# A change to a kernel

A Trainium2 kernel in Tile for eight cores. Each change is traced through the code before it is run; then its result is given, and at the end why.

## The inputs

From the reference program:

~~~python
D_MODEL = 1024
BATCH = 1
SEQ = 512
DEPTH = 2
CHUNK = 64
N_META = 16
N_MIXERS = 2
ATTN_WINDOW = 128
WINDOW_CHUNKS = ATTN_WINDOW // CHUNK
HEAD_DIM = 64
N_Q_HEADS = D_MODEL // HEAD_DIM
N_KV_HEADS = N_Q_HEADS // 4
GQA_GROUP = N_Q_HEADS // N_KV_HEADS
Q_DIM = N_Q_HEADS * HEAD_DIM
KV_DIM = N_KV_HEADS * HEAD_DIM
QKV_DIM = Q_DIM + 2 * KV_DIM
GLA_HEADS = 4
GLA_KEY_DIM = D_MODEL // 2
GLA_VAL_DIM = D_MODEL
GLA_DK = GLA_KEY_DIM // GLA_HEADS
GLA_DV = GLA_VAL_DIM // GLA_HEADS
GLA_GATE_RANK = 16
GLA_TAU = 16.0
GLA_IN_DIM = 2 * GLA_KEY_DIM + 2 * GLA_VAL_DIM + GLA_GATE_RANK
N_GROUPS = 4
EXPERTS_PER_GROUP = 4
N_EXPERTS = N_GROUPS * EXPERTS_PER_GROUP
TOP_K = 2
D_EXPERT = D_MODEL // 4
DEEPNORM_ALPHA = (2 * DEPTH) ** 0.25
DEEPNORM_BETA = (8 * DEPTH) ** -0.25
LN_EPS = 1e-5
RMS_EPS = 1e-6
N_ATTN_LAYERS = (DEPTH + 1) // 2
N_GLA_LAYERS = DEPTH // 2
kernel_name = "hybrid_swa_sink_gla_hier_moe_deepnorm"
_drawn_inputs = setup_float32
def setup_float32(seed: int = 0) -> dict:
    key = jax.random.key(0)
    ks = jax.random.split(key, 24)
    def w(k, shape, fan_in, gain=1.0):
        return jax.random.normal(k, shape, jnp.float32) * (fan_in ** -0.5) * gain
    na, ng = N_ATTN_LAYERS, N_GLA_LAYERS
    return {
        'x': jax.random.normal(ks[0], (BATCH, SEQ, D_MODEL), jnp.float32),
        'meta_tokens': jax.random.normal(ks[1], (N_META, D_MODEL), jnp.float32),
        'attn_w_in': w(ks[2], (na, D_MODEL, QKV_DIM), D_MODEL),
        'attn_sinks': 0.5 * jax.random.normal(ks[3], (na, N_Q_HEADS), jnp.float32),
        'attn_w_out': w(ks[4], (na, Q_DIM, D_MODEL), Q_DIM, DEEPNORM_BETA),
        'gla_w_in': w(ks[5], (ng, D_MODEL, GLA_IN_DIM), D_MODEL),
        'gla_w_gate_up': w(ks[6], (ng, GLA_GATE_RANK, GLA_KEY_DIM), GLA_GATE_RANK),
        'gla_b_gate': 0.1 * jax.random.normal(ks[7], (ng, GLA_KEY_DIM), jnp.float32),
        'gla_norm_g': 1.0 + 0.02 * jax.random.normal(ks[8], (ng, GLA_VAL_DIM), jnp.float32),
        'gla_w_out': w(ks[9], (ng, GLA_VAL_DIM, D_MODEL), GLA_VAL_DIM, DEEPNORM_BETA),
        'moe_w_group': w(ks[10], (DEPTH, D_MODEL, N_GROUPS), D_MODEL),
        'moe_b_group': 0.01 * jax.random.normal(ks[11], (DEPTH, N_GROUPS), jnp.float32),
        'moe_w_router': w(ks[12], (DEPTH, N_GROUPS, D_MODEL, EXPERTS_PER_GROUP), D_MODEL),
        'moe_b_router': 0.01 * jax.random.normal(ks[13], (DEPTH, N_GROUPS, EXPERTS_PER_GROUP), jnp.float32),
        'moe_w_gate': w(ks[14], (DEPTH, N_EXPERTS, D_MODEL, D_EXPERT), D_MODEL),
        'moe_w_up': w(ks[15], (DEPTH, N_EXPERTS, D_MODEL, D_EXPERT), D_MODEL),
        'moe_w_down': w(ks[16], (DEPTH, N_EXPERTS, D_EXPERT, D_MODEL), D_EXPERT, DEEPNORM_BETA),
        'ln_g': 1.0 + 0.02 * jax.random.normal(ks[17], (DEPTH, 2, D_MODEL), jnp.float32),
        'ln_b': 0.02 * jax.random.normal(ks[18], (DEPTH, 2, D_MODEL), jnp.float32),
    }
def setup_float32(seed=0):
    import zlib
    import numpy as np
    out = dict(_drawn_inputs(seed))
    spreads = {}
    factors = {'attn_sinks': 6.341,
     'gla_b_gate': 4.829,
     'gla_norm_g': 8.0,
     'moe_b_group': 5.502,
     'moe_b_router': 8.0}
    for name, (base, spread) in spreads.items():
        noise = np.random.default_rng([zlib.crc32(name.encode()), seed]).standard_normal(out[name].shape)
        drawn = base * np.exp(spread * noise) if base else spread * noise
        out[name] = __import__('jax').numpy.asarray(drawn.astype(out[name].dtype))
    for name, factor in factors.items():
        out[name] = (out[name] * factor).astype(out[name].dtype)
    return out
def setup_inputs():
    return {k: jnp.asarray(v).astype(jnp.bfloat16) for k, v in setup_float32(0).items()}
~~~

## The kernel

This version passes the check below. Parts that the changes do not touch are left out, as marked.

~~~python
import ml_dtypes
import numpy as np
import concourse.bass as bass
from concourse import mybir
F32 = mybir.dt.float32
BF16 = mybir.dt.bfloat16
AF = mybir.ActivationFunctionType
ALU = mybir.AluOpType
AX = mybir.AxisListType
GROUPS = [list(range(8))]
D = 1024
KT = 8
T = 80
NM = 16
C = 20
ALPHA = 4.0 ** 0.25
LN_EPS = 1e-5
RMS_EPS = 1e-6
def input_shard_spec():
    return {}
def _tables():
    own = np.arange(8)[:, None] * 64 + NM + np.arange(64)[None, :]
# ... lines 23 to 38 left out
def kernel(tc, ins, outs):
# ... lines 40 to 45 left out
    with (
        tc.tile_pool(name="wts", bufs=1) as wp,
        tc.tile_pool(name="act", bufs=1) as ap,
        tc.tile_pool(name="ps", bufs=5, space=bass.MemoryType.PSUM) as pp,
        tc.tile_pool(name="psm", bufs=1, space=bass.MemoryType.PSUM) as pm,
        tc.tile_pool(name="psw", bufs=1, space=bass.MemoryType.PSUM) as pw,
        tc.manual_schedule(),
    ):
        def bank(shape, dt=F32):
            return pp.tile(shape, dt, name="bk", tag="bk")
        def mbank(n):
            return pm.tile([T, 512], F32, name="mx", tag=f"mx{n}")
        sync = nc.sync.dma_start
        def run(dense):
            def cols(src, lo, n, name, tag=None):
                w = wp.tile([128, KT, n], BF16, name=name, tag=tag or name)
                sync(out=w[:], in_=src[:, lo:lo + n].rearrange("(k p) n -> p k n", p=128))
                return w
            warm_in = ap.tile([128, 512], BF16, name="warm_in")
            nc.vector.memset(warm_in[:], 0.0)
            warm_out = pw.tile([128, 512], F32, name="warm_out")
            def warm(n):
                for _ in range(n):
                    nc.tensor.matmul(warm_out[:], lhsT=warm_in[:, 0:128], rhs=warm_in[:], start=True, stop=True)
            awi = ins["attn_w_in"][0]
            xm = ap.tile([T, D], BF16, name="xm")
            xp = ap.tile([64, D], BF16, name="xp")
            dist = ap.tile([T, 144], F32, name="dist")
            m0 = ap.tile([128, 2], F32, name="m0")
            cstb = ap.tile([128, 3, 128], BF16, name="cstb")
            sinkb = ap.tile([T, 16], BF16, name="sinkb")
# ... lines 77 to 90 left out
            def load_rows(src, name):
                out = []
                for q in range(4):
                    w = wp.tile([128, 2, D], BF16, name=f"{name}{q}", tag=f"ao{q}")
                    d = sync(out=w[:], in_=src[q * 256:(q + 1) * 256, :].rearrange("(k p) n -> p k n", p=128))
                    out.append(w)
                    if q == 0:
                        first = d
                return out, first
            wAO, _ = load_rows(ins["attn_w_out"][0], "wAO")
            wr = ap.tile([128, 2, 5, 32], BF16, name="wr")
            g8 = ap.tile([128, 2, 2, 8], BF16, name="g8")
            brow = ap.tile([1, 2, 20], BF16, name="brow")
            rows = ap.tile([76, 128], BF16, name="rows")
# ... lines 105 to 116 left out
            ]
            lng_b = [None] * 4
            lnb_b = [None] * 4
            def load_ln(i, inst=None):
                g_ = ap.tile([T, D], BF16, name=f"lng{i}")
                b_ = ap.tile([T, D], BF16, name=f"lnb{i}")
                d = sync(out=g_[:], in_=ins["ln_g"][i // 2, i % 2:i % 2 + 1, :].to_broadcast([T, D]))
                if inst is not None:
                    after([d], inst)
                sync(out=b_[:], in_=ins["ln_b"][i // 2, i % 2:i % 2 + 1, :].to_broadcast([T, D]))
                lng_b[i] = g_
                lnb_b[i] = b_
            wg, wu, wd = {}, {}, {}
            def load_moe(i, inst=None):
# ... lines 131 to 133 left out
                for e in range(2):
                    ts = []
                    for j, (nm, kk) in enumerate((("moe_w_gate", KT), ("moe_w_up", KT), ("moe_w_down", 2))):
                        t = wp.tile([128, kk, 2048 // kk], BF16, name=f"m{i}{e}{j}", tag=f"{pre}{e * 3 + j}")
# ... lines 138 to 146 left out
            alI = ap.tile([128, 128], F32, name="alI")
            nc.gpsimd.tensor_scalar(out=alI[:], in0=cstb[:, 0, :], scalar1=ALPHA, scalar2=None, op0=ALU.mult)
            alH = ap.tile([128, 128], BF16, name="alH")
            nc.gpsimd.tensor_copy(alH[:], alI[:])
            alL = ap.tile([128, 128], BF16, name="alL")
            nc.gpsimd.tensor_tensor(out=alL[:], in0=alI[:], in1=alH[:], op=ALU.subtract)
            for j in (0, 1, 3, 4, 5, 6, 2):
                pool_loads[j]()
            cst = ap.tile([128, 3, 128], F32, name="cst")
            ident = cst[:, 0, :]
            iota1 = ap.tile([T, 16, C], F32, name="iota1")
            ones32 = ap.tile([128, 128], F32, name="ones32")
            onesb = ap.tile([128, 128], BF16, name="onesb")
            sink = ap.tile([T, 16], F32, name="sink")
            def exp_table():
                nc.scalar.preload_act_table_set("natural_log_exp_and_others")
            def silu_table():
                nc.scalar.preload_act_table(AF.Silu)
            eps = ap.tile([128, 2], F32, name="eps")
            nc.vector.memset(eps[:, 0:1], LN_EPS)
            nc.vector.memset(eps[:, 1:2], RMS_EPS)
            gW = ap.tile([128, 2, 5, 8, 4], F32, name="gW")
            rb = ap.tile([T, 2, 2, 20], F32, name="rb")
            lnT = ap.tile([128, 76], F32, name="lnT")
            bW = ap.tile([128, 2, 5, 8, 4], F32, name="bW")
            su = ap.tile([128, 2, 2, 20], F32, name="su")
            def setup_pool():
                nc.gpsimd.memset(ones32[:], 1.0)
                wv = wr[:].rearrange("p i s (k n) -> p i s k n", n=4)
                for i in range(2):
                    gb = g8[:, 0, i, None, :, None].to_broadcast([128, 5, 8, 4])
                    bb = g8[:, 1, i, None, :, None].to_broadcast([128, 5, 8, 4])
                    nc.gpsimd.tensor_tensor(out=gW[:, i], in0=wv[:, i], in1=gb, op=ALU.mult)
                    nc.gpsimd.tensor_tensor(out=bW[:, i], in0=wv[:, i], in1=bb, op=ALU.mult)
                nc.gpsimd.tensor_copy(cst[:], cstb[:])
                nc.gpsimd.memset(onesb[:], 1.0)
                nc.gpsimd.iota(iota1[:], pattern=[[0, 16], [1, C]], base=1, channel_multiplier=0, allow_small_or_imprecise_dtypes=True)
            def setup_dve(i):
                nc.vector.tensor_reduce(out=su[:, i, 0, :].rearrange("p (s n) -> p s n", n=4), in_=gW[:, i].rearrange("p s k n -> p s n k"), axis=AX.X, op=ALU.add)
                nc.vector.tensor_reduce(out=su[:, i, 1, :].rearrange("p (s n) -> p s n", n=4), in_=bW[:, i].rearrange("p s k n -> p s n k"), axis=AX.X, op=ALU.add)
                nc.vector.tensor_tensor(out=su[0:1, i, 1, :], in0=su[0:1, i, 1, :], in1=brow[:, i, :], op=ALU.add)
            def setup_pe(i):
                pb = bank([T, 40])
                nc.tensor.matmul(pb[:], lhsT=ones32[:, 0:T], rhs=su[:, i].rearrange("p c n -> p (c n)"), start=True, stop=True)
                nc.vector.tensor_copy(rb[:, i].rearrange("p c n -> p (c n)"), pb[:])
            def setup_lnT():
                pt = bank([128, 76], BF16)
                nc.tensor.transpose(pt[:], rows[:], identb[0:76, 0:76])
                nc.vector.tensor_copy(lnT[:], pt[:])
            def lg(idx, k):
                return lnT[:, idx * 8 + k:idx * 8 + k + 1]
            def lb(idx, k):
                return lnT[:, 32 + idx * 8 + k:33 + idx * 8 + k]
            def stats(mix):
                st = ap.tile([T, 2, 6], F32, name="ln_st")
                for n in range(2):
                    nc.vector.bn_stats(out=st[:, n, :], in_=mix[n][:])
                mv = ap.tile([T, 2], F32, name="ln_mv")
                nc.vector.bn_aggr(out=mv[:], in_=st[:])
                rs = ap.tile([T, 1], F32, name="ln_rs")
                return mv
            def rstd(mv):
                rs = ap.tile([T, 1], F32, name="ln_rs")
                nc.scalar.activation(out=rs[:], in_=mv[:, 1:2], func=AF.Ln, bias=eps[0:T, 0:1])
                nc.scalar.activation(out=rs[:], in_=rs[:], func=AF.Exp, scale=-0.5)
                return rs
            def neg_mean(mv, rs):
                nmr = ap.tile([T, 1], F32, name="ln_nmr")
                nc.vector.scalar_tensor_tensor(out=nmr[:], in0=mv[:, 0:1], scalar=-1.0, in1=rs[:], op0=ALU.mult, op1=ALU.mult)
                return nmr
            def copy_r(mix, order=(0, 1)):
                r = ap.tile([T, D], F32, name="ln_r")
                for n in order:
                    nc.scalar.copy(r[:, n * 512:(n + 1) * 512], mix[n][:])
                return r
            def xhat(r, mv, rs, nmr):
                x = ap.tile([T, D], BF16, name="xhb")
                nc.vector.tensor_scalar(out=x[:, 0:640], in0=r[:, 0:640], scalar1=mv[:, 0:1], scalar2=rs[:], op0=ALU.subtract, op1=ALU.mult)
                nc.scalar.activation(out=x[:, 640:1024], in_=r[:, 640:1024], func=AF.Identity, scale=rs[:], bias=nmr[:])
                return x
            def half(n):
                return slice(n * 512, (n + 1) * 512)
            def center(idx, src, dst, mv, n):
                nc.vector.scalar_tensor_tensor(out=dst[:, half(n)], in0=src, scalar=mv[:, 0:1], in1=lng_b[idx][:, half(n)], op0=ALU.subtract, op1=ALU.mult)
            def scale_add(idx, u, rs, out, s):
                nc.vector.scalar_tensor_tensor(out=out[:, s], in0=u[:, s], scalar=rs[:], in1=lnb_b[idx][:, s], op0=ALU.mult, op1=ALU.add)
            ovn = ap.tile([T, 16], F32, name="ovn")
            ovc = ap.tile([T, 2], F32, name="ovc")
            ovp = []
            opened = []
            ovi = ap.tile([1, 1], mybir.dt.int32, name="ovi")
            def residual(mix, h, n):
                if True:
                    nc.tensor.matmul(mix[n][:], lhsT=alI[0:T, 0:T], rhs=h[:, n * 512:(n + 1) * 512], start=True, stop=False)
            def combine_scale(mp, lgt, gm, t8, emf, sel):
                ngm = mp.tile([T, 2], F32, name="ngm")
                nc.vector.tensor_scalar_mul(ngm[:, 0:1], gm[:], -1.0)
                nc.vector.tensor_scalar_mul(ngm[:, 1:2], t8[:, 0:1], -1.0)
                eg = mp.tile([T, 4], F32, name="eg")
                gs = mp.tile([T, 1], F32, name="gs")
                nc.scalar.activation(out=eg[:], in_=lgt[:, 0:4], func=AF.Exp, bias=ngm[:, 0:1], accum_out=gs[:])
                ee = mp.tile([T, 16], F32, name="ee")
                nc.scalar.activation(out=ee[:], in_=emf, func=AF.Exp, bias=ngm[:, 1:2])
                e2 = mp.tile([T, 1], F32, name="e2")
                nc.scalar.activation(out=e2[:], in_=t8[:, 1:2], func=AF.Exp, bias=ngm[:, 1:2])
                silu_table()
                den = mp.tile([T, 1], F32, name="den")
                nc.vector.scalar_tensor_tensor(out=den[:], in0=e2[:], scalar=1.0, in1=gs[:], op0=ALU.add, op1=ALU.mult)
                nc.vector.reciprocal(den[:], den[:])
                wt = mp.tile([T, 16], F32, name="wt")
                nc.vector.scalar_tensor_tensor(out=wt[:], in0=ee[:], scalar=den[:], in1=sel[:], op0=ALU.mult, op1=ALU.mult)
                return wt
            def write_h1(idx, u, hout):
                nc.gpsimd.tensor_tensor(out=hout[:, 512:1024], in0=u[:, 512:1024], in1=lnb_b[idx][:, 512:1024], op=ALU.add)
            def every_expert(i, mp, xb, lgt, gm, t8, emf, sel, hout):
                wt = combine_scale(mp, lgt, gm, t8, emf, sel)
                nc.vector.tensor_scalar(out=wt[:], in0=wt[:], scalar1=1.0 / ALPHA, scalar2=None, op0=ALU.mult)
                po = bank([128, KT, T], BF16)
                for k in range(KT):
                    nc.tensor.transpose(po[:, k, :], xb[:, k * 128:(k + 1) * 128], identb[0:T, 0:T])
                xo = mp.tile([128, KT, T], BF16, name="xo")
                nc.vector.tensor_copy(xo[:], po[:])
                so = mp.tile([128, 2, T], F32, name="so")
                ho = mp.tile([128, 2, T], BF16, name="ho")
                with tc.For_i(0, 16, 1) as x:
                    ws = []
                    for j, (nm, kk) in enumerate((("moe_w_gate", KT), ("moe_w_up", KT), ("moe_w_down", 2))):
                        t = wp.tile([128, kk, 2048 // kk], BF16, name=f"o{i}{j}", tag=f"t{j}")
                        sync(out=t[:], in_=ins[nm][i, bass.ds(x, 1), :, :].rearrange("o (k p) f -> p (o k) f", p=128))
                        ws.append(t)
                    pgo = bank([128, 2, T])
                    puo = bank([128, 2, T])
                    for w, p in ((ws[0], pgo), (ws[1], puo)):
                        for ft in range(2):
                            for k in range(KT):
                                nc.tensor.matmul(p[:, ft, :], lhsT=w[:, k, ft * 128:(ft + 1) * 128], rhs=xo[:, k, :], start=(k == 0), stop=(k == KT - 1))
                    nc.scalar.activation(out=so[:], in_=pgo[:], func=AF.Silu)
                    nc.vector.tensor_tensor(out=ho[:], in0=so[:], in1=puo[:], op=ALU.mult)
                    for n in range(2):
                        py = bank([T, 512])
                        for ft in range(2):
                            nc.tensor.matmul(py[:], lhsT=ho[:, ft, :], rhs=ws[2][:, ft, half(n)], start=(ft == 0), stop=(ft == 1))
                        nc.vector.scalar_tensor_tensor(out=hout[:, half(n)], in0=py[:], scalar=wt[:, bass.ds(x, 1)], in1=hout[:, half(n)], op0=ALU.mult, op1=ALU.add)
                exp_table()
                if i == 0:
                    setup_dve(1)
                    setup_pe(1)
                    setup_lnT()
                    m = mark()
                    load_gla1(m)
                    gv0_half(1, m)
                    load_gla2(m)
                out = [mbank(0), mbank(1)]
                for n in range(2):
                    nc.tensor.matmul(out[n][:], lhsT=alI[0:T, 0:T], rhs=hout[:, half(n)], start=True, stop=True)
                return out
            def moe(i, mix, hout, after_dispatch, after_return, later=()):
                idx = 2 * i
                with tc.tile_pool(name=f"moe{i}", bufs=1, reuse_waits="tile") as mp:
                    r = copy_r(mix)
                    mv = stats(mix)
                    warm(2)
                    if i == 0:
                        setup_pe(0)
                    xt = mp.tile([128, KT, T], F32, name="xt")
                    u = mp.tile([T, D], F32, name="u")
                    rv = r[:].rearrange("t (p k) -> t p k", k=8)
                    for q in range(2):
                        pb = bank([128, 4, T])
                        for k in range(4):
                            nc.tensor.transpose(pb[:, k, :], rv[:, :, q * 4 + k], ident[0:T, 0:T])
                        if q == 1:
                            rs = rstd(mv)
                        nc.scalar.copy(xt[:, q * 4:q * 4 + 4, :], pb[:])
                    warm(2)
                    center(idx, r[:, 0:512], u, mv, 0)
                    pl = bank([T, 20])
                    for k in range(KT):
                        nc.tensor.matmul(pl[:].rearrange("p (s n) -> p s n", n=4), lhsT=xt[:, k, :], rhs=gW[:, i, :, k, :], start=(k == 0), stop=(k == KT - 1))
                    warm(5)
                    nmr = neg_mean(mv, rs)
                    nc.scalar.activation(out=u[:, 512:1024], in_=r[:, 512:1024], func=AF.Identity, scale=rs[:], bias=nmr[:])
                    xb = ap.tile([T, D], BF16, name="xhb")
                    nc.gpsimd.tensor_tensor(out=u[:, 512:1024], in0=u[:, 512:1024], in1=lng_b[idx][:, 512:1024], op=ALU.mult)
                    nc.gpsimd.tensor_tensor(out=xb[:, 512:1024], in0=u[:, 512:1024], in1=lnb_b[idx][:, 512:1024], op=ALU.add)
                    c1 = mp.tile([T, 20], F32, name="c1")
                    nc.vector.scalar_tensor_tensor(out=c1[:], in0=rb[:, i, 0, :], scalar=nmr[:], in1=rb[:, i, 1, :], op0=ALU.mult, op1=ALU.add)
                    scale_add(idx, u, rs, xb, half(0))
                    lgt = mp.tile([T, 20], F32, name="lgt")
                    nc.vector.scalar_tensor_tensor(out=lgt[:], in0=pl[:], scalar=rs[:], in1=c1[:], op0=ALU.mult, op1=ALU.add)
                    gm = mp.tile([T, 1], F32, name="gm")
                    nc.vector.tensor_reduce(out=gm[:], in_=lgt[:, 0:4], axis=AX.X, op=ALU.max)
                    pen = mp.tile([T, 4], F32, name="pen")
                    nc.vector.tensor_scalar(out=pen[:], in0=lgt[:, 0:4], scalar1=gm[:], scalar2=1.0, op0=ALU.is_ge, op1=ALU.subtract)
                    em = mp.tile([T, 4, 4], F32, name="em")
                    nc.vector.scalar_tensor_tensor(out=em[:], in0=pen[:, :, None].to_broadcast([T, 4, 4]), scalar=1e30, in1=lgt[:, 4:20].rearrange("p (g e) -> p g e", g=4), op0=ALU.mult, op1=ALU.add)
                    emf = em[:].rearrange("p g e -> p (g e)")
                    t8 = mp.tile([T, 8], F32, name="t8")
                    nc.vector.max(out=t8[:], in_=emf)
                    sel = mp.tile([T, 16], BF16, name="sel")
                    nc.vector.tensor_scalar(out=sel[:], in0=emf, scalar1=t8[:, 1:2], scalar2=m0[0:T, 1:2], op0=ALU.is_ge, op1=ALU.mult)
                    if dense:
                        scale_add(idx, u, rs, hout, half(0))
                        write_h1(idx, u, hout)
                        return every_expert(i, mp, xb, lgt, gm, t8, emf, sel, hout)
                    pq = bank([T, 16])
                    nc.tensor.matmul(pq[:], lhsT=ustrict, rhs=sel[:], start=True, stop=True)
                    warm(3)
                    posm = mp.tile([T, 16], F32, name="posm")
                    nc.vector.scalar_tensor_tensor(out=posm[:], in0=pq[:], scalar=1.0, in1=sel[:], op0=ALU.add, op1=ALU.mult)
                    dsp = mp.tile([T, 2, 8, C], BF16, name="dsp")
                    iv = iota1[:].rearrange("p (s e) c -> p e s c", e=2)
# ... lines 359 to 361 left out
                    snd = [mp.tile([128, 8, KT * C], BF16, name=f"snd{e}") for e in range(2)]
                    rcv = [mp.tile([128, 8, KT * C], BF16, name=f"rcv{i}{e}") for e in range(2)]
                    snv = [t[:].rearrange("p s (k c) -> p k s c", c=C) for t in snd]
                    rcv_v = [t[:].rearrange("p s (k c) -> p s k c", c=C) for t in rcv]
                    for e in range(2):
                        for j, (lo, hi) in enumerate(((0, 3), (3, 6), (6, 8))):
                            pg = bank([128, 3, 8 * C])
                            for k in range(lo, hi):
                                nc.tensor.matmul(pg[:, k - lo, :], lhsT=xb[:, k * 128:(k + 1) * 128], rhs=dsp[:, e].rearrange("p s c -> p (s c)"), start=True, stop=True)
                            src = pg[:, 0:hi - lo, :].rearrange("p k (s c) -> p k s c", c=C)
                            if (e + j) % 2 == 0:
                                nc.scalar.copy(snv[e][:, lo:hi], src)
                            else:
                                nc.vector.tensor_copy(snv[e][:, lo:hi], src)
                    out = [None, mbank(1)]
                    with tc.collective(replica_groups=GROUPS, shared_outs=[t[:] for t in rcv], sems=2) as cc:
                        write_h1(idx, u, hout)
                        residual(out, hout, 1)
                        incs = [cc.remote_dma_broadcast_einops(rcv[e][:], snd[e][:], remote_sem=cc.sems[e], rearrange="R p S f -> S p R f") for e in range(2)]
                        after_dispatch(mark())
                        for e in range(2):
                            cc.wait_inc(cc.sems[e], incs[e], acquire=[rcv[e][:]])
                    wt = combine_scale(mp, lgt, gm, t8, emf, sel)
                    wv = wt[:].rearrange("p (s e) -> p e s", e=2)
                    dq = mp.tile([T, 2, 128], BF16, name="dq")
                    dq2 = mp.tile([T, 2, 32], BF16, name="dq2")
                    for e in range(2):
                        nc.vector.tensor_tensor(out=dq[:, e].rearrange("p (s c) -> p s c", s=8), in0=dsp[:, e, :, 0:16], in1=wv[:, e, :, None].to_broadcast([T, 8, 16]), op=ALU.mult)
                        nc.vector.tensor_tensor(out=dq2[:, e].rearrange("p (s c) -> p s c", s=8), in0=dsp[:, e, :, 16:C], in1=wv[:, e, :, None].to_broadcast([T, 8, C - 16]), op=ALU.mult)
                    scale_add(idx, u, rs, hout, half(0))
                    nc.vector.tensor_scalar(out=ovn[:], in0=posm[:], scalar1=C + 0.5, scalar2=None, op0=ALU.is_gt)
                    nc.vector.tensor_reduce(out=ovc[:, i:i + 1], in_=ovn[:], axis=AX.X, op=ALU.add)
                    warm(3)
                    def combine_weights():
                        pt = bank([128, 3, T], BF16)
                        for e in range(2):
                            nc.tensor.transpose(pt[:, e, :], dq[:, e, :], identb[0:T, 0:T])
                        nc.tensor.transpose(pt[0:64, 2, :], dq2[:].rearrange("p e c -> p (e c)"), identb[0:T, 0:T])
                        dwT = mp.tile([128, 3, T], BF16, name="dwT")
                        nc.vector.tensor_copy(dwT[:, 0:2, :], pt[:, 0:2, :])
                        nc.vector.tensor_copy(dwT[0:64, 2, :], pt[0:64, 2, :])
                        return dwT
                    y1 = mp.tile([128, 2, D], BF16, name="y1")
                    y2 = mp.tile([64, D + 2 * i], BF16, name="y2")
                    z1 = mp.tile([128, 2, D], BF16, name=f"z1{i}")
                    z2 = mp.tile([64, D + 2 * i], BF16, name=f"z2{i}")
                    has = [mp.tile([128, 2, 128], BF16, name=f"ha{e}") for e in range(2)]
                    hcs = [mp.tile([128, 2, 32], BF16, name=f"hc{e}") for e in range(2)]
                    def hidden(e, ft):
                        ha, hc = has[e], hcs[e]
                        pgt = bank([128, 8, C])
                        put = bank([128, 8, C])
                        for w, p in ((wg[i, e], pgt), (wu[i, e], put)):
                            for k in range(KT):
                                nc.tensor.matmul(p[:], lhsT=w[:, k, ft * 128:(ft + 1) * 128], rhs=rcv_v[e][:, :, k, :], start=(k == 0), stop=(k == KT - 1))
                        sg = mp.tile([128, 8, C], F32, name="sg", bufs=2)
                        nc.scalar.activation(out=sg[:], in_=pgt[:], func=AF.Silu)
                        nc.vector.tensor_tensor(out=ha[:, ft].rearrange("p (s c) -> p s c", s=8), in0=sg[:, :, 0:16], in1=put[:, :, 0:16], op=ALU.mult)
                        nc.vector.tensor_tensor(out=hc[:, ft].rearrange("p (s c) -> p s c", s=8), in0=sg[:, :, 16:C], in1=put[:, :, 16:C], op=ALU.mult)
                    def down_few(n):
                        pb = bank([64, 512])
                        for ft in range(2):
                            for e in range(2):
                                o = slice(e * 32, e * 32 + 32)
                                nc.tensor.matmul(pb[o, :], lhsT=hcs[e][:, ft], rhs=wd[i, e][:, ft, half(n)], start=(ft == 0), stop=(ft == 1))
                        nc.scalar.copy(y2[:, half(n)], pb[:])
                    def down(e, n, split=False):
                        pa = pm.tile([128, 512], F32, name="mx", tag="mx0") if (e, n) in ((0, 0), (1, 0)) else bank([128, 512])
                        for ft in range(2):
                            nc.tensor.matmul(pa[:], lhsT=has[e][:, ft], rhs=wd[i, e][:, ft, half(n)], start=(ft == 0), stop=(ft == 1))
                        nc.vector.tensor_copy(y1[:, e, half(n)], pa[:])
                    hidden(0, 0)
                    dwT = combine_weights()
# ... lines 435 to 456 left out
                    if True:
# ... lines 458 to 462 left out
                        for e in range(2):
                            o = slice(e * 32, e * 32 + 32)
                            incs.append(cc.remote_dma_broadcast_einops(z2[o, :], y2[o, :], remote_sem=cc.sems[2], rearrange=pat, sizes={"a": 4}))
                        after_return(mark())
# ... lines 467 to 471 left out
                    out[0] = mbank(0)
                    residual(out, hout, 0)
                    for n in range(2):
                        nc.tensor.matmul(out[n][:], lhsT=dwT[:, 0, :], rhs=z1[:, 0, n * 512:(n + 1) * 512], start=False, stop=False)
                    for n in range(2):
                        s = slice(n * 512, (n + 1) * 512)
                        nc.tensor.matmul(out[n][:], lhsT=dwT[:, 1, :], rhs=z1[:, 1, s], start=False, stop=False)
                    for n in range(2):
                        s = slice(n * 512, (n + 1) * 512)
                        nc.tensor.matmul(out[n][:], lhsT=dwT[0:64, 2, :], rhs=z2[:, s], start=False, stop=True)
                    if i == 1:
# ... lines 483 to 486 left out
            marks = ap.tile([1, 8], F32, name="marks")
            nmark = [0]
            def mark():
                nmark[0] += 1
                return nc.gpsimd.memset(marks[:, nmark[0]:nmark[0] + 1], 0.0)
            def after(dmas, inst):
                for d in dmas:
                    tc.add_manual_dep(d.ins, inst.ins.name, mybir.DependencyInfo(mybir.DependencyClass.Sync, mybir.DependencyReason.DATA), reason="bulk load behind the exchange")
            attn_cm = tc.tile_pool(name="attn", bufs=1, reuse_waits="tile")
            at = attn_cm.__enter__()
            exp_table()
            warm(9)
            nc.vector.tensor_copy(sink[:], sinkb[:])
            xT = at.tile([128, KT, 144], BF16, name="xT")
            v = at.tile([72, 2, 4, 65], BF16, name="v")
# ... lines 502 to 518 left out
            bias = at.tile([T, 16, 144], F32, name="bias")
            def make_bias(lo, hi):
                for h in range(lo, hi):
                    nc.vector.tensor_scalar(out=bias[:, h, :], in0=dist[:], scalar1=-slopes[h], scalar2=None, op0=ALU.mult)
            make_bias(0, 8)
            setup_pool()
            for j in range(7, 11):
                pool_loads[j]()
            kT = at.tile([128, 4, 144], BF16, name="kT")
            for j in range(2):
# ... lines 529 to 531 left out
                for b in range(2):
                    src = pk[b * 64:b * 64 + 64, :]
                    for o in (0, 64):
                        if j == 0:
                            nc.vector.tensor_copy(kT[o:o + 64, 2 * j + b, :], src)
                        else:
                            nc.scalar.copy(kT[o:o + 64, 2 * j + b, :], src)
            pv = bank([72, 2, 4, 64])
            for b in range(2):
# ... lines 541 to 544 left out
            prob = at.tile([T, 16, 144], BF16, name="prob")
            mx = at.tile([T, 16], F32, name="mx")
            negm = at.tile([T, 16], F32, name="negm")
            es = at.tile([T, 16], F32, name="es")
            rden = at.tile([T, 16], F32, name="rden")
            pT = at.tile([72, 16, 2, T], BF16, name="pT")
            osb = at.tile([T, 16, 64], BF16, name="osb")
            oT = at.tile([128, KT, T], BF16, name="oT")
            qTs = {}
            def queries(q):
                pq = bank([128, 2, T])
                for m in range(2):
                    for k in range(KT):
                        nc.tensor.matmul(pq[:, m, :], lhsT=wQ[q][:, k, m * 128:(m + 1) * 128], rhs=xT[:, k, 0:T], start=(k == 0), stop=(k == KT - 1))
                qTs[q] = at.tile([128, 2, T], BF16, name="qT", bufs=3)
                nc.scalar.activation(out=qTs[q][:], in_=pq[:], func=AF.Copy, scale=0.125)
            sbs = {}
            def scores(q):
                sb = at.tile([T, 4, 144], F32, name="sb", bufs=2)
                for half in range(2):
                    ps = bank([T, 2, 144])
                    o = slice(half * 64, half * 64 + 64)
                    for jj in range(2):
                        nc.tensor.matmul(ps[:, jj, :], lhsT=qTs[q][o, jj, :], rhs=kT[o, q, :], start=True, stop=True)
                    for jj in range(2):
                        h = q * 4 + half + 2 * jj
                        nc.vector.tensor_tensor_reduce(out=sb[:, half + 2 * jj, :], in0=ps[:, jj, :], in1=bias[:, h, :], scale=1.0, scalar=sink[:, h:h + 1], op0=ALU.add, op1=ALU.max, accum_out=mx[:, h:h + 1])
                sbs[q] = sb
            def soften(q):
                gs = slice(q * 4, q * 4 + 4)
                sb = sbs[q]
                nc.vector.tensor_scalar_mul(negm[:, gs], mx[:, gs], -1.0)
                for hh in range(4):
                    h = q * 4 + hh
                    nc.scalar.activation(out=prob[:, h, :], in_=sb[:, hh, :], func=AF.Exp, bias=negm[:, h:h + 1])
                nc.vector.tensor_tensor(out=es[:, gs], in0=sink[:, gs], in1=negm[:, gs], op=ALU.add)
                nc.scalar.activation(out=es[:, gs], in_=es[:, gs], func=AF.Exp)
            def flip(q, both=False, act=False):
                for j in range(2):
                    pb = bank([72, 2, 2, T], BF16)
                    for hh in range(2):
                        for b in range(2):
                            nc.tensor.transpose(pb[:, hh, b, :], prob[:, q * 4 + 2 * j + hh, b * 72:(b + 1) * 72], identb[0:T, 0:T])
                    dst = pT[:, q * 4 + 2 * j:q * 4 + 2 * j + 2]
                    if (j == 0 or both) and not act:
                        nc.vector.tensor_copy(dst, pb[:])
                    else:
                        nc.scalar.copy(dst, pb[:])
            def values(q):
                po = bank([T, 4, 65])
                for hh in range(4):
                    for b in range(2):
                        nc.tensor.matmul(po[:, hh, :], lhsT=pT[:, q * 4 + hh, b, :], rhs=v[:, b, q, :], start=(b == 0), stop=(b == 1))
                gs = slice(q * 4, q * 4 + 4)
                nc.vector.tensor_tensor(out=rden[:, gs], in0=es[:, gs], in1=po[:, :, 64], op=ALU.add)
                nc.vector.reciprocal(rden[:, gs], rden[:, gs])
                nc.vector.tensor_tensor(out=osb[:, gs, :], in0=po[:, :, 0:64], in1=rden[:, gs, None].to_broadcast([T, 4, 64]), op=ALU.mult)
            mix = [mbank(0), mbank(1)]
            def turn(q):
                pb = bank([128, 2, T], BF16)
                ov = osb[:].rearrange("p h d -> p (h d)")
                for j in range(2):
                    k = q * 2 + j
                    nc.tensor.transpose(pb[:, j, :], ov[:, k * 128:(k + 1) * 128], identb[0:T, 0:T])
                nc.vector.tensor_copy(oT[:, q * 2:q * 2 + 2], pb[:])
            def project(q):
                for n in range(2):
                    for j in range(2):
                        nc.tensor.matmul(mix[n][:], lhsT=oT[:, q * 2 + j, :], rhs=wAO[q][:, j, n * 512:(n + 1) * 512], start=False, stop=(q == 3 and j == 1))
# ... lines 614 to 621 left out
            scores(1)
            warm(2)
            queries(2)
            soften(1)
            flip(0)
            scores(2)
            warm(2)
            queries(3)
            soften(2)
            values(0)
            flip(1)
            scores(3)
            warm(2)
            soften(3)
            turn(0)
            values(1)
            warm(3)
            flip(2, both=True)
            project(0)
# ... lines 641 to 653 left out
            def gated_cols(lo, n, name, inst):
                w = wp.tile([128, KT, n], BF16, name=name, tag=name)
                d = sync(out=w[:], in_=giw[:, lo:lo + n].rearrange("(k p) n -> p k n", p=128))
                after([d], inst)
                gw[name] = w
            w_gu = ap.tile([17, 512], BF16, name="w_gu")
            def load_gla1(inst):
                gated_cols(3072, 16, "gl", inst)
                sync(out=w_gu[0:16, :], in_=ins["gla_w_gate_up"][0])
                sync(out=w_gu[16:17, :], in_=ins["gla_b_gate"][:, :])
                gated_cols(512, 512, "gk", inst)
                gv0_half(0, inst)
            def gv0_half(j, inst):
                if j == 0:
                    gw["gv0"] = wp.tile([128, KT, 512], BF16, name="gv0", tag="gv0")
                d = sync(out=gw["gv0"][:, 4 * j:4 * j + 4, :], in_=giw[j * 512:(j + 1) * 512, 1024:1536].rearrange("(k p) n -> p k n", p=128))
                after([d], inst)
            def load_gla2(inst):
                gated_cols(1536, 512, "gv1", inst)
                gated_cols(0, 512, "gq", inst)
                gated_cols(2048, 512, "gr0", inst)
                gated_cols(2560, 512, "gr1", inst)
                load_go(0)
            def load_go(q, inst=None):
                w = wp.tile([128, 2, D], BF16, name=f"wGO{q}", tag=f"ao{q}")
                d = sync(out=w[:], in_=ins["gla_w_out"][0, q * 256:(q + 1) * 256, :].rearrange("(k p) n -> p k n", p=128))
                if inst is not None:
                    after([d], inst)
                gw[f"go{q}"] = w
            def load_gla3(inst):
                load_go(1, inst)
                load_go(2, inst)
            def load_gla4(inst):
                load_go(3, inst)
                load_ln(2, inst)
                load_moe(1)
                load_ln(3)
            h1 = ap.tile([T, D], F32, name="h1")
            msr32 = ap.tile([128, 8, 66], F32, name="msr")
            stg = ap.tile([128, 8, 128], BF16, name="stg")
# ... lines 694 to 698 left out
            r = copy_r(y, (1, 0))
            mv = stats(y)
            rs = rstd(mv)
            nmr = neg_mean(mv, rs)
            xb = xhat(r, mv, rs, nmr)
            warm(15)
            gla_cm = tc.tile_pool(name="gla", bufs=1, reuse_waits="tile")
            gp = gla_cm.__enter__()
            hT = gp.tile([128, KT, T], BF16, name="hT")
            pbs = [bank([128, 5, T], BF16), bank([128, 3, T], BF16)]
            for k in range(KT):
                nc.tensor.transpose(pbs[k // 5][:, k % 5, :], xb[:, k * 128:(k + 1) * 128], identb[0:T, 0:T])
            warm(3)
            for k in range(5):
                nc.vector.tensor_scalar(out=hT[:, k, :], in0=pbs[0][:, k, :], scalar1=lg(1, k), scalar2=lb(1, k), op0=ALU.mult, op1=ALU.add)
            for k in range(5, KT):
                nc.scalar.activation(out=hT[:, k, :], in_=pbs[1][:, k - 5, :], func=AF.Identity, scale=lg(1, k), bias=lb(1, k))
            gl = gp.tile([17, 2, T], BF16, name="gl")
            nc.gpsimd.memset(gl[:, 0, :], 1.0)
            smask = gp.tile([128, 4, T], F32, name="smask")
# ... lines 719 to 722 left out
            def proj_T(w, n):
                p = bank([128, n, T])
                for h in range(n):
                    for k in range(KT):
                        nc.tensor.matmul(p[:, h, :], lhsT=w[:, k, h * 128:(h + 1) * 128], rhs=hT[:, k, :], start=(k == 0), stop=(k == KT - 1))
                return p
# ... lines 729 to 731 left out
            nc.vector.tensor_copy(gl[0:16, 0, :], pgl[:])
            nc.vector.tensor_tensor(out=gl[0:16, 1, :], in0=pgl[:], in1=gl[0:16, 0, :], op=ALU.subtract)
            pk = bank([128, 4, T])
            def keys(h):
                for k in range(KT):
                    nc.tensor.matmul(pk[:, h, :], lhsT=gw["gk"][:, k, h * 128:(h + 1) * 128], rhs=hT[:, k, :], start=(k == 0), stop=(k == KT - 1))
# ... lines 738 to 742 left out
            za = gp.tile([128, 4, T], F32, name="za")
            nc.scalar.activation(out=za[:], in_=pz[:], func=AF.Abs)
            nc.scalar.activation(out=za[:], in_=za[:], func=AF.Exp, scale=-1.0)
            nc.scalar.activation(out=za[:], in_=za[:], func=AF.Ln, bias=1.0)
            for h in range(1, 4):
                keys(h)
            vt = gp.tile([T, D], BF16, name="vt")
            vT = gp.tile([128, 8, T], BF16, name="vT")
            pv0 = proj_T(gw["gv0"], 4)
            nc.scalar.copy(vT[:, 0:4, :], pv0[:])
            la = gp.tile([128, 4, T], F32, name="la")
            nc.vector.scalar_tensor_tensor(out=la[:], in0=pz[:], scalar=0.0, in1=za[:], op0=ALU.min, op1=ALU.subtract)
            bc = gp.tile([128, 4, T], F32, name="bc")
            fl = "p h t -> p (h t)"
            nc.vector.tensor_tensor_scan(out=bc[:].rearrange(fl), data0=smask[:].rearrange(fl), data1=la[:].rearrange(fl), initial=0.0, op0=ALU.mult, op1=ALU.add)
            einv = gp.tile([128, 4, T], F32, name="einv")
            nc.scalar.activation(out=einv[:], in_=bc[:], func=AF.Exp, scale=-1.0 / 16)
            msg32 = gp.tile([128, 8, 66], F32, name="msg")
            msg = msg32[:].bitcast(BF16)
            msr = msr32[:].bitcast(BF16)
            nc.gpsimd.memset(msg32[:, :, 65], 0.0)
            dl = gp.tile([128, 4], F32, name="dl")
            nc.scalar.activation(out=dl[:], in_=bc[:, :, T - 1], func=AF.Exp, scale=1.0 / 16)
            nc.gpsimd.tensor_copy(msg32[:, :, 64].rearrange("p (h s) -> p h s", h=4), dl[:, :, None].to_broadcast([128, 4, 2]))
            kib = gp.tile([128, 4, T], BF16, name="kib")
# ... lines 768 to 778 left out
            fv = "t a b -> t (a b)"
            nc.scalar.activation(out=vt[:, 0:512], in_=pvt[0][:].rearrange(fv), func=AF.Copy, scale=m0[0:T, 1:2])
            keT = gp.tile([T, 4, 128], BF16, name="keT")
            nc.vector.tensor_copy(keT[:], pke[:])
            nc.scalar.activation(out=vt[:, 512:1024], in_=pvt[1][:].rearrange(fv), func=AF.Copy, scale=m0[0:T, 1:2])
            def state(h):
                pS = bank([128, 2, 128])
                nc.tensor.matmul(pS[:], lhsT=keT[:, h, :], rhs=vt[:, h * 256:(h + 1) * 256], start=True, stop=True)
                if h % 2 == 0:
                    nc.vector.tensor_scalar(out=msg[:, 2 * h:2 * h + 2, 0:128], in0=pS[:], scalar1=dl[:, h:h + 1], scalar2=None, op0=ALU.mult)
                else:
                    nc.scalar.activation(out=msg[:, 2 * h:2 * h + 2, 0:128], in_=pS[:], func=AF.Copy, scale=dl[:, h:h + 1])
            state(0)
            state(1)
            state(2)
            state(3)
            edec = gp.tile([128, 4, T], F32, name="edec")
            nc.scalar.activation(out=edec[:], in_=bc[:], func=AF.Exp, scale=1.0 / 16)
            silu_table()
            inc = cc_hops.remote_dma_broadcast_einops(msr32[:], msg32[:], remote_sem=cc_hops.sems[sem0], rearrange="R p S f -> S p R f")
# ... lines 799 to 801 left out
            qd = gp.tile([128, 4, T], BF16, name="qd")
# ... lines 803 to 806 left out
            stt = gp.tile([128, 8, 128], F32, name="stt")
            stb = gp.tile([128, 8, 128], BF16, name="stb")
            nc.gpsimd.memset(stb[:, 0, :], 0.0)
            nc.scalar.copy(stb[:, 1, :], msr[:, 0, 0:128])
            for j in range(1, 7):
                for o in (0, 64):
                    prev = stt[:, j, o:o + 64] if j > 1 else msr[:, 0, o:o + 64]
                    dst = stt if j < 6 else stb
                    nc.vector.scalar_tensor_tensor(out=dst[:, j + 1, o:o + 64], in0=prev, scalar=msr32[:, j, 64:65], in1=msr[:, j, o:o + 64], op0=ALU.mult, op1=ALU.add)
                if j < 6:
                    nc.scalar.copy(stb[:, j + 1, :], stt[:, j + 1, :])
            aT = gp.tile([T, 4, T], BF16, name="aT")
# ... lines 819 to 823 left out
            gate = gp.tile([128, 8, T], F32, name="gate")
            for n in range(2):
                pr = proj_T(gw[f"gr{n}"], 4)
                nc.scalar.activation(out=gate[:, n * 4:n * 4 + 4, :], in_=pr[:], func=AF.Silu)
                nc.vector.tensor_tensor(out=gate[:, n * 4:n * 4 + 4, :], in0=gate[:, n * 4:n * 4 + 4, :], in1=lnT[:, 64 + n * 4:68 + n * 4, None].to_broadcast([128, 4, T]), op=ALU.mult)
            exp_table()
            mix2 = [mbank(0), mbank(1)]
            for k in range(KT):
                o = mix2[k // 4][:, (k % 4) * 128:(k % 4 + 1) * 128]
                nc.tensor.matmul(o, lhsT=hT[:, k, :], rhs=alH[:], start=(k % 4 == 0), stop=False)
                nc.tensor.matmul(o, lhsT=hT[:, k, :], rhs=alL[:], start=False, stop=False)
            warm(3)
            sq = gp.tile([128, 4, 2, T], BF16, name="sq")
            u0 = gp.tile([128, 4, 2, T], F32, name="u0")
            og = gp.tile([128, 4, 2, T], BF16, name="og")
            ms = gp.tile([128, 4, T], F32, name="ms")
            gv = gate[:].rearrange("p (h j) t -> p h j t", j=2)
            def heads(h):
                po = bank([128, 2, T])
                for j in range(2):
                    nc.tensor.matmul(po[:, j, :], lhsT=vt[:, h * 256 + j * 128:h * 256 + (j + 1) * 128], rhs=aT[:, h, :], start=True, stop=False)
                    nc.tensor.matmul(po[:, j, :], lhsT=stg[:, 2 * h + j, :], rhs=qd[:, h, :], start=False, stop=True)
                nc.scalar.activation(out=sq[:, h], in_=po[:], func=AF.Square)
                nc.vector.tensor_tensor(out=u0[:, h], in0=po[:], in1=gv[:, h], op=ALU.mult)
            def normed(h):
                pss = bank([128, T])
                for j in range(2):
                    nc.tensor.matmul(pss[:], lhsT=onesb[:], rhs=sq[:, h, j, :], start=(j == 0), stop=(j == 1))
                nc.scalar.activation(out=ms[:, h, :], in_=pss[:], func=AF.Ln, scale=1.0 / 256, bias=eps[:, 1:2])
                nc.scalar.activation(out=ms[:, h, :], in_=ms[:, h, :], func=AF.Exp, scale=-0.5)
                nc.vector.tensor_tensor(out=og[:, h], in0=u0[:, h], in1=ms[:, h, None, :].to_broadcast([128, 2, T]), op=ALU.mult)
            def outward(n, h):
                for k in (2 * h, 2 * h + 1):
                    nc.tensor.matmul(mix2[n][:], lhsT=og[:, h, k % 2, :], rhs=gw[f"go{h}"][:, k % 2, half(n)], start=False, stop=(k == KT - 1))
# ... lines 858 to 873 left out
            h3 = ap.tile([T, D], F32, name="h1")
# ... lines 875 to 877 left out
            fin_cm = tc.tile_pool(name="finp", bufs=1, reuse_waits="tile")
            fp = fin_cm.__enter__()
            fin = fp.tile([T, D], BF16, name="fin")
            u = fp.tile([T, D], F32, name="u")
# ... lines 882 to 888 left out
            if not dense:
                ovf = ap.tile([1, 1], F32, name="ovf")
                nc.vector.tensor_reduce(out=ovf[:], in_=ovp[0][:], axis=AX.X, op=ALU.add)
                nc.vector.tensor_copy(ovi[:], ovf[:])
            allo = [fp.tile([64, 8, 256], BF16, name=f"allo{n}") for n in range(4)]
# ... lines 894 to 905 left out
~~~

## The check

Each version is built for the chip and then run in the instruction-level simulator with its race detector on. The run must end, and the outputs must be finite and agree with the reference within bounds. A version can fail by a data race, a semaphore race, a deadlock, NaN or inf, wrong values, a read of memory that it has not written, or a refusal by the build. The simulator fills memory that was never written with NaN and refuses most reads of bytes that still belong to an earlier tile. Tile gives a tile its slot at its first write; tiles of one tag take their slots in the order in which the code first writes them, while other ready work may be reordered; a deadlock over slots is found when the kernel is built. The race detector takes semaphore waits and drains, with what follows from them, as order. Queue order serves between TensorE's matmuls and transposes, except in the row-tile case below; on another engine it does not order a compute instruction's write after an earlier compute instruction's read, whatever the distance. It also counts as data races, when nothing orders them, two engines on one PSUM bank and 32-partition quadrant, reads included; two matmuls from different row tiles of one tiling mode into one bank and quadrant; and two Pool instructions in which different Q7 cores both read or both write the same 16 partitions, the cores being counted from each operand's start partition. A wait on an engine's compute instruction covers its earlier compute instructions. Most reads of SBUF or PSUM bytes last written under another tensor's name are refused, padding included.

## Change 1, to the kernel above

~~~diff
--- before.py
+++ after.py
@@ -10,6 +10,7 @@
 GROUPS = [list(range(8))]
 D = 1024
 KT = 8
+SPL = 576
 T = 80
 NM = 16
 C = 20
@@ -226,8 +227,6 @@
                 return x
             def half(n):
                 return slice(n * 512, (n + 1) * 512)
-            def center(idx, src, dst, mv, n):
-                nc.vector.scalar_tensor_tensor(out=dst[:, half(n)], in0=src, scalar=mv[:, 0:1], in1=lng_b[idx][:, half(n)], op0=ALU.subtract, op1=ALU.mult)
             def scale_add(idx, u, rs, out, s):
                 nc.vector.scalar_tensor_tensor(out=out[:, s], in0=u[:, s], scalar=rs[:], in1=lnb_b[idx][:, s], op0=ALU.mult, op1=ALU.add)
             ovn = ap.tile([T, 16], F32, name="ovn")
@@ -257,7 +256,7 @@
                 nc.vector.scalar_tensor_tensor(out=wt[:], in0=ee[:], scalar=den[:], in1=sel[:], op0=ALU.mult, op1=ALU.mult)
                 return wt
             def write_h1(idx, u, hout):
-                nc.gpsimd.tensor_tensor(out=hout[:, 512:1024], in0=u[:, 512:1024], in1=lnb_b[idx][:, 512:1024], op=ALU.add)
+                nc.gpsimd.tensor_tensor(out=hout[:, SPL:D], in0=u[:, SPL:D], in1=lnb_b[idx][:, SPL:D], op=ALU.add)
             def every_expert(i, mp, xb, lgt, gm, t8, emf, sel, hout):
                 wt = combine_scale(mp, lgt, gm, t8, emf, sel)
                 nc.vector.tensor_scalar(out=wt[:], in0=wt[:], scalar1=1.0 / ALPHA, scalar2=None, op0=ALU.mult)
@@ -315,23 +314,22 @@
                         pb = bank([128, 4, T])
                         for k in range(4):
                             nc.tensor.transpose(pb[:, k, :], rv[:, :, q * 4 + k], ident[0:T, 0:T])
-                        if q == 1:
-                            rs = rstd(mv)
                         nc.scalar.copy(xt[:, q * 4:q * 4 + 4, :], pb[:])
-                    warm(2)
-                    center(idx, r[:, 0:512], u, mv, 0)
+                    rs = rstd(mv)
+                    warm(1)
+                    nc.vector.scalar_tensor_tensor(out=u[:, 0:SPL], in0=r[:, 0:SPL], scalar=mv[:, 0:1], in1=lng_b[idx][:, 0:SPL], op0=ALU.subtract, op1=ALU.mult)
+                    nmr = neg_mean(mv, rs)
                     pl = bank([T, 20])
                     for k in range(KT):
                         nc.tensor.matmul(pl[:].rearrange("p (s n) -> p s n", n=4), lhsT=xt[:, k, :], rhs=gW[:, i, :, k, :], start=(k == 0), stop=(k == KT - 1))
                     warm(5)
-                    nmr = neg_mean(mv, rs)
-                    nc.scalar.activation(out=u[:, 512:1024], in_=r[:, 512:1024], func=AF.Identity, scale=rs[:], bias=nmr[:])
+                    nc.scalar.activation(out=u[:, SPL:D], in_=r[:, SPL:D], func=AF.Identity, scale=rs[:], bias=nmr[:])
                     xb = ap.tile([T, D], BF16, name="xhb")
-                    nc.gpsimd.tensor_tensor(out=u[:, 512:1024], in0=u[:, 512:1024], in1=lng_b[idx][:, 512:1024], op=ALU.mult)
-                    nc.gpsimd.tensor_tensor(out=xb[:, 512:1024], in0=u[:, 512:1024], in1=lnb_b[idx][:, 512:1024], op=ALU.add)
+                    nc.gpsimd.tensor_tensor(out=u[:, SPL:D], in0=u[:, SPL:D], in1=lng_b[idx][:, SPL:D], op=ALU.mult)
+                    nc.gpsimd.tensor_tensor(out=xb[:, SPL:D], in0=u[:, SPL:D], in1=lnb_b[idx][:, SPL:D], op=ALU.add)
                     c1 = mp.tile([T, 20], F32, name="c1")
                     nc.vector.scalar_tensor_tensor(out=c1[:], in0=rb[:, i, 0, :], scalar=nmr[:], in1=rb[:, i, 1, :], op0=ALU.mult, op1=ALU.add)
-                    scale_add(idx, u, rs, xb, half(0))
+                    scale_add(idx, u, rs, xb, slice(0, SPL // 2))
                     lgt = mp.tile([T, 20], F32, name="lgt")
                     nc.vector.scalar_tensor_tensor(out=lgt[:], in0=pl[:], scalar=rs[:], in1=c1[:], op0=ALU.mult, op1=ALU.add)
                     gm = mp.tile([T, 1], F32, name="gm")
@@ -345,8 +343,9 @@
                     nc.vector.max(out=t8[:], in_=emf)
                     sel = mp.tile([T, 16], BF16, name="sel")
                     nc.vector.tensor_scalar(out=sel[:], in0=emf, scalar1=t8[:, 1:2], scalar2=m0[0:T, 1:2], op0=ALU.is_ge, op1=ALU.mult)
+                    scale_add(idx, u, rs, xb, slice(SPL // 2, SPL))
                     if dense:
-                        scale_add(idx, u, rs, hout, half(0))
+                        scale_add(idx, u, rs, hout, slice(0, SPL))
                         write_h1(idx, u, hout)
                         return every_expert(i, mp, xb, lgt, gm, t8, emf, sel, hout)
                     pq = bank([T, 16])
@@ -388,7 +387,7 @@
                     for e in range(2):
                         nc.vector.tensor_tensor(out=dq[:, e].rearrange("p (s c) -> p s c", s=8), in0=dsp[:, e, :, 0:16], in1=wv[:, e, :, None].to_broadcast([T, 8, 16]), op=ALU.mult)
                         nc.vector.tensor_tensor(out=dq2[:, e].rearrange("p (s c) -> p s c", s=8), in0=dsp[:, e, :, 16:C], in1=wv[:, e, :, None].to_broadcast([T, 8, C - 16]), op=ALU.mult)
-                    scale_add(idx, u, rs, hout, half(0))
+                    scale_add(idx, u, rs, hout, slice(0, SPL))
                     nc.vector.tensor_scalar(out=ovn[:], in0=posm[:], scalar1=C + 0.5, scalar2=None, op0=ALU.is_gt)
                     nc.vector.tensor_reduce(out=ovc[:, i:i + 1], in_=ovn[:], axis=AX.X, op=ALU.add)
                     warm(3)
~~~

### Trace

1. The diff, hunk by hunk.
 - Adds `SPL = 576` at module level.
 - Removes the helper `center`, which wrote `dst[:, half(n)]` on VectorE.
 - `write_h1`: the Pool write to `hout` shrinks from columns 512:1024 to 576:1024.
 - `moe`: `rs = rstd(mv)` moves after both `xt` copies; `warm(2)` becomes `warm(1)`; the centring of `u` covers 0:576; `neg_mean` moves ahead of the `pl` matmuls.
 - The ScalarE write of `u` and the two Pool ops cover 576:1024; the first `scale_add` to `xb` covers 0:288.
 - A second `scale_add` to `xb` covers 288:576 after `sel`.
 - Dense branch: `scale_add` to `hout` covers 0:576.
 - Sparse branch after the collective: `scale_add` to `hout` covers 0:576.
 - No new tile, tag, PSUM bank or semaphore.

2. `SPL` and shapes. 1024 - 576 = 448 columns on ScalarE and Pool, 576 on VectorE; 576 // 2 = 288. `u`, `r` and `lng_b` slices agree in each instruction: 0:576 against 0:576, 576:1024 against 576:1024. All operands are SBUF, start at partition 0 and have T = 80 partitions. Pool receives no PSUM operand. An fp32 start at 576 is byte 2304 and a bf16 start at 576 is byte 1152, both element aligned. The new operands are legal.

3. Removal of `center`. The one printed caller is the line in `moe`, and the diff replaces it. Lines 435 to 456, 483 to 486 and 882 to 888 are left out, so a caller there cannot be checked; nothing is concluded from that.

4. The move of `rstd`. Are `rs` and `nmr` written before they are read? `rs` comes from the `Ln` and `Exp` activations, then `neg_mean(mv, rs)` reads it, then the activation on `u[:, SPL:D]` reads `rs` and `nmr`. The `c1`, `lgt` and `scale_add` lines come later still. The inputs `mv` (from `stats`) and `eps` are earlier. The two copies into `xt` need only `pb`. Tile orders these true dependencies with semaphores, so the move closes.

5. `warm(1)`. It issues one matmul fewer to `warm_out`, with `start=True, stop=True`; nothing printed reads `warm_out`. It affects only the PE's activity.

6. `u`, column by column. Columns 0:576 come from the VectorE centring, which yields (r - mean) * g without rs. Columns 576:1024 come from ScalarE as r*rs + nmr, and Pool then multiplies by g. So the first part still needs rs and the second does not. `scale_add` supplies rs and beta on 0:288 and 288:576; Pool adds beta on 576:1024. Every `xb` column is written once: 0:288, 288:576, 576:1024. Do the dispatch matmuls see the late middle part? They read `xb[:, k * 128:(k + 1) * 128]`, which for k = 2 is 256:384, spanning two VectorE writes, and for k = 4 is 512:640, spanning VectorE and Pool. All three writes precede the `pg` loop in the code, so Tile puts a wait on each writer. Values and order of `xb` are right.

7. Dense branch. `scale_add(idx, u, rs, hout, slice(0, SPL))` and then `write_h1` cover 0:576 and 576:1024 before `every_expert` reads `hout`. `xb` is also complete before its transposes, because the second `scale_add` stands above `if dense:`. This path is complete.

8. Sparse branch, `hout`. In the collective the code runs `write_h1(idx, u, hout)` and then `residual(out, hout, 1)`. The body of `residual` is a matmul with `rhs=h[:, n * 512:(n + 1) * 512]`, so for n = 1 it reads `hout[:, 512:1024]` into `out[1]` with `start=True, stop=False`. `write_h1` now supplies only `hout[:, SPL:D]`, that is 576:1024. Who writes 512:576 before this read? The remaining writer is `scale_add(idx, u, rs, hout, slice(0, SPL))`, which stands after the collective, after `cc.wait_inc`, `combine_scale` and the `dq` loops.

9. Could Tile move that write ahead of the read? Dependencies follow the traced order: the matmul reads first and the VectorE write comes second, a write after a read. Tile makes the write wait for the matmul, so there is no race, but the matmul certainly precedes the write. Before the change the split sat at 512, exactly the `half` boundary, so `residual(out, hout, 1)` had its whole range from `write_h1`.

10. What do the bytes hold at the first call? `h1 = ap.tile([T, D], F32, name="h1")` is declared shortly before the layers run, and the printed code writes nothing to it before. The call that passes it to `moe(0, ...)` lies in omitted lines, but `hout` is a parameter and all its printed sparse writes are in step 8. Columns 512:576 are 64 fp32 = 256 bytes on each of 80 partitions, never written. The simulator fills such bytes with NaN, so the matmul reads uninitialised memory and puts NaN into 64 columns of `out[1]`.

11. Does anything later replace them? The `dwT` matmuls use `start=False` on `out[1]`, so they add to what is there; the Trainium skill's PSUM page says a matmul without `first_mm` accumulates where the bit is set. NaN stays and would feed the next layer norm. For layer 1, `h3` shares the name and so the tag `h1`; columns 512:576 would then still hold the earlier tile's data.

12. `residual(out, hout, 0)` reads `hout[:, 0:512]` after the return exchange, and `scale_add` over 0:576 precedes it. That read is covered.

13. Ranking. The read of `hout[:, 512:576]` ahead of its only writer happens on every sparse pass, on every schedule, and is first met in layer 0's dispatch collective. NaN downstream is its consequence. The forecast is a read of memory never written, with NaN as the nearest other label.

Verdict before the run: it reads memory that it has not written, or goes out of bounds (chance of passing: 3 in 100).

### Result

The version read memory that it had not written, or went out of bounds.

~~~text
concourse.bass_interp.WorkerFailure: Worker process crashed during simulation: 1 (exit code 1), 2 (exit code 1), 3 (exit code 1), 4 (exit code 1), 5 (exit code 1), 6 (exit code 1), 7 (exit code 1), 8 (exit code 1)
Worker 1 raised RuntimeError: Attempt to read data for sbuf tensor h1_614 (id: 74) accessed memory that's partially uninitialized
(The other workers' errors are in this exception's `raised`, and on stderr.)
~~~

## Trying a fix

Step 8 found it: the message's tensor `h1_614` is layer 0's `hout`, partially uninitialized because `residual(out, hout, 1)` reads 512:1024 while only 576:1024 is written. Columns 512:576 need VectorE's write before that matmul; the later write can then return to 0:512.

~~~diff
--- before.py
+++ after.py
@@ -373,4 +373,5 @@
                             else:
                                 nc.vector.tensor_copy(snv[e][:, lo:hi], src)
+                    scale_add(idx, u, rs, hout, slice(512, SPL))
                     out = [None, mbank(1)]
                     with tc.collective(replica_groups=GROUPS, shared_outs=[t[:] for t in rcv], sems=2) as cc:
@@ -388,5 +389,5 @@
                         nc.vector.tensor_tensor(out=dq[:, e].rearrange("p (s c) -> p s c", s=8), in0=dsp[:, e, :, 0:16], in1=wv[:, e, :, None].to_broadcast([T, 8, 16]), op=ALU.mult)
                         nc.vector.tensor_tensor(out=dq2[:, e].rearrange("p (s c) -> p s c", s=8), in0=dsp[:, e, :, 16:C], in1=wv[:, e, :, None].to_broadcast([T, 8, C - 16]), op=ALU.mult)
-                    scale_add(idx, u, rs, hout, slice(0, SPL))
+                    scale_add(idx, u, rs, hout, half(0))
                     nc.vector.tensor_scalar(out=ovn[:], in0=posm[:], scalar1=C + 0.5, scalar2=None, op0=ALU.is_gt)
                     nc.vector.tensor_reduce(out=ovc[:, i:i + 1], in_=ovn[:], axis=AX.X, op=ALU.add)
~~~

The second-half residual now finds 512:576 written by VectorE and 576:1024 by Pool, both earlier in the code; 0:512 is written before the first-half residual. The pieces are disjoint and need no new tile. For layer 1 the slot of `h1` is claimed slightly earlier, by VectorE, after its printed layer 0 readers. The remaining risk is a second fault hidden by the first, likely only in left-out lines. Chance of passing: 90 in 100.

The patched version passed the check.

The run confirms that `hout[:, 512:1024]` is now complete before it is read; it was not run on a chip. The patch cures the fault and keeps the 576 split. It gives up only that 64 columns of `hout` are written after the exchange; an extra VectorE instruction now stands before it. "layer 0's `hout`" rests on a left-out call: the message names a tensor, not an instruction. The run tested both hunks together.

## Why change 1 failed

A matmul reads every column of its moving operand, and Tile's dependencies follow the traced order, so each column needs a writer above the read; a writer below it can only wait for it. That follows from the range in `residual` and the place of `scale_add` after the collective. In the earlier kernel `write_h1` covered 512:1024, exactly the half that is read.

A chip would be harmed too: by the code, the matmul would put ALPHA times whatever bytes lie in those columns into `out[1]` in place of the residual, and nothing printed later replaces that contribution (not run).

The trace in hindsight. Steps 8 and 9 decided it, and their column ranges hold.

Step 10 rested on the left-out call `moe(0, ...)` and on lines not printed for the claim that nothing wrote `h1` earlier; the refusal bears out the unwritten bytes, but `h3` carries the same name, so layer 0 stays likely. Step 10 also places the declaration of `h1` before the layers run, but the printed attention code stands above it; the forecast does not depend on that. Step 3 left a possible unseen caller of `center` open; the patched version also lacks `center` and passed, which settles it. The NaN that step 10 puts into `out[1]`, and step 11, on NaN carried further and on layer 1, were never reached by the run: the simulator refused the read itself.

To carry over. When a split point between two writers of one buffer moves, compare it with the fixed column range of every reader placed between those writers, here `residual` at 512 against `SPL` at 576.
